# A change to a kernel

A Trainium2 kernel in raw Bass. Each change is traced through the code before it is run; then its result is given, and at the end why.

## The inputs

From the reference program:

~~~python
D_MODEL = 1024
BATCH = 1
SEQ = 512
DEPTH = 2
CHUNK = 64
Q_BLOCK = 128
DSA_Q_BLOCK = 64
ROPE_THETA = 10000.0
HEAD_DIM = 64
LN_EPS = 1e-5
DIFF_HEADS = 4
DIFF_V_DIM = 2 * HEAD_DIM
DSA_HEADS = 8
IDX_HEADS = 4
DSA_TOPK_MAX = 256
IDX_W_SCALE = (IDX_HEADS * HEAD_DIM) ** -0.5
FOX_HEADS = 8
N_BRANCH = 3
BRANCH_WIDTH = 512
N_EXPERTS = 32
N_GROUPS = 4
EXPERTS_PER_GROUP = N_EXPERTS // N_GROUPS
TOP_K = 2
D_EXPERT = 512
MOE_BLOCK = 128
DEEPNORM_ALPHA = (2 * DEPTH) ** 0.25
DEEPNORM_BETA = (8 * DEPTH) ** -0.25
DIFF_QK_WIDTH = DIFF_HEADS * 2 * HEAD_DIM
DIFF_V_WIDTH = DIFF_HEADS * DIFF_V_DIM
DSA_WIDTH = DSA_HEADS * HEAD_DIM
IDX_Q_WIDTH = IDX_HEADS * HEAD_DIM
FOX_WIDTH = FOX_HEADS * HEAD_DIM
IN_SPLITS = (DIFF_QK_WIDTH, DIFF_QK_WIDTH, DIFF_V_WIDTH,
             DSA_WIDTH, DSA_WIDTH, DSA_WIDTH,
             IDX_Q_WIDTH, HEAD_DIM, IDX_HEADS,
             FOX_WIDTH, FOX_WIDTH, FOX_WIDTH, FOX_HEADS,
             N_BRANCH * D_MODEL)
def setup_inputs(seed: int = 0) -> dict:
    key = jax.random.key(seed)
    ks = jax.random.split(key, 20)
    def nrm(k, shape, scale):
        return jax.random.normal(k, shape, jnp.float32) * scale
    x = nrm(ks[0], (BATCH, SEQ, D_MODEL), 1.0)
    offset = jax.random.randint(ks[1], (BATCH, 1), 0, SEQ, dtype=jnp.int32)
    positions = offset + jnp.arange(SEQ, dtype=jnp.int32)[None, :]
    return {
        'x': x,
        'positions': positions,
        'ln_in_g': 1.0 + nrm(ks[2], (D_MODEL,), 0.02),
        'ln_in_b': nrm(ks[3], (D_MODEL,), 0.02),
        'w_in': nrm(ks[4], (DEPTH, D_MODEL, IN_WIDTH), D_MODEL ** -0.5),
        'b_forget': 3.0 + nrm(ks[5], (DEPTH, FOX_HEADS), 0.5),
        'diff_lam': nrm(ks[6], (DEPTH, 4, HEAD_DIM), 0.1),
        'diff_norm_g': 1.0 + nrm(ks[7], (DEPTH, DIFF_V_DIM), 0.02),
        'w_br': nrm(ks[8], (DEPTH, N_BRANCH, BRANCH_WIDTH, D_MODEL),
                    BRANCH_WIDTH ** -0.5 * DEEPNORM_BETA),
        'w_o': nrm(ks[9], (DEPTH, D_MODEL, D_MODEL), D_MODEL ** -0.5 * DEEPNORM_BETA),
        'ln1_g': 1.0 + nrm(ks[10], (DEPTH, D_MODEL), 0.02),
        'ln1_b': nrm(ks[11], (DEPTH, D_MODEL), 0.02),
        'w_router': nrm(ks[12], (D_MODEL, N_EXPERTS), D_MODEL ** -0.5),
        'b_router': nrm(ks[13], (N_EXPERTS,), 0.01),
        'w_gate': nrm(ks[14], (DEPTH, N_EXPERTS, D_MODEL, D_EXPERT), D_MODEL ** -0.5),
        'w_up': nrm(ks[15], (DEPTH, N_EXPERTS, D_MODEL, D_EXPERT), D_MODEL ** -0.5),
        'w_down': nrm(ks[16], (DEPTH, N_EXPERTS, D_EXPERT, D_MODEL),
                      D_EXPERT ** -0.5 * DEEPNORM_BETA),
        'ln2_g': 1.0 + nrm(ks[17], (DEPTH, D_MODEL), 0.02),
        'ln2_b': nrm(ks[18], (DEPTH, D_MODEL), 0.02),
    }
def setup_inputs(seed=0):
    import zlib
    import numpy as np
    out = dict(_drawn_inputs(seed))
    spreads = {}
    factors = {'diff_norm_g': 3.552}
    for name, (base, spread) in spreads.items():
        noise = np.random.default_rng([zlib.crc32(name.encode()), seed]).standard_normal(out[name].shape)
        drawn = base * np.exp(spread * noise) if base else spread * noise
        out[name] = __import__('jax').numpy.asarray(drawn.astype(out[name].dtype))
    for name, factor in factors.items():
        out[name] = (out[name] * factor).astype(out[name].dtype)
    return out
~~~

## The kernel

This version passes the check below. Parts that the changes do not touch are left out, as marked.

~~~python
import math
from contextlib import ExitStack
import numpy as np
import concourse.bass as bass
from concourse import mybir
ALU = mybir.AluOpType
ACT = mybir.ActivationFunctionType
AX = mybir.AxisListType
F32 = mybir.dt.float32
BF16 = mybir.dt.bfloat16
I32 = mybir.dt.int32
F32R = mybir.dt.float32r
U32 = mybir.dt.uint32
P = 128
T = 512
NT = T // P
D = 1024
KD = D // P
DEPTH = 2
assert DEPTH == 2
HD = 64
# ... lines 22 to 32 left out
FE = DE // P
BW = 512
KB = BW // P
IDX_H = 4
W_IN = 8012
COL = dict(dq=0, dk=512, dv=1024, sq=1536, sk=2048, sv=2560, iq=3072, ik=3328, iw=3392,
           fq=3396, fk=3908, fv=4420, ff=4932, g=4940)
BRANCHES = ("f", "d", "s")
# ... lines 41 to 48 stand in the diff
NBLK = NEXP + NOV
EPT = NEXP
NTURN = NEXP // EPT
RING = 4
MRING = 3
XRING = RING + 8
PIECE = 4096
# ... lines 56 to 64 left out
UNIT = PIECE // 4
# ... lines 66 to 69 left out
class Signal:
    def __init__(self, book, name, sem, turns=NTURN):
        self.book, self.sem, self.turns = book, sem, turns
        self.total = book.totals.setdefault(name, dict(pre=0, layer=0, pair=0, tail=0, post=0, over=0))
        self.marks = book.marks.setdefault(name, {})
        self.n = dict.fromkeys(self.total, 0)
        book.live[name] = self.n
    def tick(self, key=None, by=1):
        s = self.book.scope
        self.n[s] += by
        if key is not None:
            self.marks[key] = (s, self.n[s])
        return by
# ... lines 83 to 96 left out
    def at(self, key, l=0, i=NTURN - 1):
        s, n = self.marks.get(key, ("pre", 0))
        return self.value(s, n, l, i)
    def start(self, l=0, i=0):
        return self.value(self.book.scope if self.book.scope == "pair" else "layer", 0, l, i)
    def now(self, l=0, i=NTURN - 1):
# ... lines 103 to 105 left out
        self.totals, self.marks, self.live, self.where, self.scope = {}, {}, {}, {}, "pre"
# ... lines 107 to 113 left out
        self.full = Signal(book, f"bank{b}", full)
        self.read = read
def trunk(nc, book, ins, out):
# ... lines 117 to 122 left out
    with ExitStack() as ctx:
# ... lines 124 to 127 left out
        ps = ctx.enter_context(nc.psum_tensor("ps", [P, 8, 512], F32))
        bank = [Bank(book, b, ps[:, b, :], ctx.enter_context(nc.semaphore(f"bank{b}_full")),
                     ctx.enter_context(nc.semaphore(f"bank{b}_read"))) for b in range(8)]
# ... lines 131 to 159 left out
        br = sb("br", [P, NEXP])
# ... lines 161 to 169 left out
        with nc.sbuf_tensor("scr_r", [P, 18176], F32R) as scr_r:
            pass
        scr = sb("scr", [P, 18176])
        qT = scr[:, 0:2048].rearrange("p (b t) -> p b t", t=T)
        kT = scr[:, 2048:4096].rearrange("p (b t) -> p b t", t=T)
# ... lines 175 to 178 left out
        oT_hi = scr_r[:, 10240:12288].rearrange("p (b t) -> p b t", t=T)
        oT_lo = scr_r[:, 0:2048].rearrange("p (b t) -> p b t", t=T)
        pbuf = scr[:, 12288:14336].rearrange("p (n j k) -> p n j k", n=2, j=2)
# ... lines 182 to 185 left out
        gate = ring[:, MRING, :].rearrange("p (c t) -> p c t", t=T)
# ... lines 187 to 191 left out
        ptb = scr[:, 14336:16384].rearrange("p (n w) -> p n w", n=2)
# ... lines 193 to 225 left out
        both = scr[:, RT + 816:RT + 880].bitcast(BF16).rearrange("p (t e) -> p t e", e=NEXP)
# ... lines 227 to 247 left out
        neg_max = [small[:, 0:2], small[:, 2:4]]
        psum_row = [small[:, 4:6], small[:, 6:8]]
        rcp = [small[:, 8:10], small[:, 10:12]]
        rcl = [small[:, 12:13], small[:, 13:14]]
        ssq = [small[:, 14:15], small[:, 15:16]]
# ... lines 253 to 291 left out
        max_ready = signal("max_ready")
        p_ready = signal("p_ready")
        ssq_ready = signal("ssq_ready")
        rms_ready = signal("rms_ready")
        o_rounded = signal("o_rounded")
# ... lines 297 to 346 left out
        units = [(name, q) for name in pieces if name[1:] != "br" and name[:2] != "wo"
# ... lines 348 to 382 left out
        def wait_unit_used(eng, name, q, l):
# ... lines 384 to 386 left out
            else:
                b = book.where.get(key, 0)
                eng.wait_ge(bank[b].full.sem, bank[b].full.at(key, l))
        last_reader = {"wo0": ("m", NT - 1, 0), "wo1": ("m", NT - 1, 1)}
        for b in BRANCHES:
            last_reader[b + "br"] = ("br", b, KD - 1)
        PIECES = [(0, 0), (0, 1)] + [p_ for e in range(1, EPT - 1) for p_ in ((e, 0), (e, 1), (e - 1, 2))]
        PIECES += [(EPT - 2, 2)] + [(EPT - 1, m) for m in range(3)]
        piece_no = {p_: n for n, p_ in enumerate(PIECES)}
        def expert_slot(e, m):
# ... lines 397 to 402 stand in the diff
            return (4, 6, 0, 2)[t] + half
        def h_bank(key, t, half):
            return c_bank(t, half) if key == "ln2" else 2 * (t % 2) + half
        def width(t):
            return (t + 1) * P
        def tile_of(n):
            return Q_ORDER[n % NT]
        def tok(t):
            return slice(t * P, (t + 1) * P)
        def two(q):
            return slice(2 * q * P, 2 * (q + 1) * P)
        def half_rows(q):
            return slice(64 * q, 64 * q + 64)
        with nc.Block() as block:
            def over_load(sp, one, j, b):
# ... lines 418 to 433 left out
            def overflow(eng, l, body):
# ... lines 435 to 437 left out
                before = eng.snap(blocks_before[eng.engine], min_val=0, max_val=NOV * DEPTH)
# ... lines 439 to 446 left out
            def _(sp):
# ... lines 448 to 458 left out
                for t in range(NT):
                    sp.dma_start(h[:, t, :], x[0, tok(t), :]).then_inc(x_land[t].sem, x_land[t].tick("x", 16))
# ... lines 461 to 468 left out
                with sp.Fori(0, DEPTH) as l:
                    book.scope = "layer"
                    one = bass.ds(l, 1)
                    def multiplied(key, i=NTURN - 1):
                        b = book.where.get(key, 0)
                        sp.wait_ge(bank[b].full.sem, bank[b].full.at(key, l, i))
# ... lines 475 to 507 left out
                    def expert_piece(n, key, cuts=1):
# ... lines 509 to 511 left out
                        for q in range(cuts):
                            part = slice(q * PIECE // cuts, (q + 1) * PIECE // cuts)
                            sp.dma_start(slots[s][:, part], src[:, part]).then_inc(land[s].sem, land[s].tick(key, 16))
# ... lines 515 to 535 left out
                    def gate_up_quarters(e, landed):
# ... lines 537 to 539 left out
                        for q in range(4):
                            cut = slice(q * UNIT, (q + 1) * UNIT)
# ... lines 542 to 555 left out
                    for q in range(4):
                        cut = slice(q * UNIT, (q + 1) * UNIT)
                        sp.dma_start(down_s[:, cut], w_down[one, last].rearrange("o q p c -> p (o q c)")[:, cut]).then_inc(
# ... lines 559 to 563 left out
                    for src, dst in zip((ln2_g, ln2_b), ln_params["ln2"]):
                        sp.dma_start(dst, src[one, :].rearrange("o c -> (o c)").partition_broadcast(P)).then_inc(
# ... lines 566 to 583 left out
                for t in range(NT):
                    sp.wait_ge(h_ready.sem, h_ready.at(("ln2", t), DEPTH - 1))
                    alone(sp)
                    sp.dma_start(out[0, tok(t), :], h[:, t, :]).then_inc(out_land.sem, out_land.tick(by=16))
                sp.wait_ge(out_land.sem, out_land.now())
                alone(sp)
            @block.tensor
            def _(pe):
                mm = nc.tensor.matmul
                turn = {"pj": 0}
                def free(b, l=0, i=0):
                    pe.wait_ge(bank[b].read, bank[b].full.now(l, i))
                def filled(ins, b, key):
                    book.where[key] = b
                    ins.then_inc(bank[b].full.sem, bank[b].full.tick(key))
                def in_sbuf(b, key, l=0, i=NTURN - 1):
                    pe.wait_ge(bank[b].read, bank[b].full.at(key, l, i))
# ... lines 601 to 641 left out
                def index_logits(l):
# ... lines 643 to 657 left out
                    for t in range(1, NT):
# ... lines 659 to 667 left out
                        for hd in range(IDX_H):
                            free(hd, l)
                            rows = slice(HD * (hd % 2), HD * (hd % 2) + HD)
# ... lines 671 to 674 left out
                def queries_keys_values(br, l):
# ... lines 676 to 679 left out
                    first = turn["pj"]
                    turn["pj"] += NT
                    for q in range(4):
                        w = unit(name, q, l)
                        for t in range(NT):
                            b = (first + t) % 4
                            if q == 0:
                                free(b, l)
                            for k in range(2):
                                ins = split_product(bank[b].t, hT(2 * q + k, tok(t)), w(k), q + k == 0, q + k == 4)
# ... lines 690 to 692 left out
                            ins.then_inc(unit_used.sem, unit_used.tick((name, q)))
                def attention(br, l):
                    if br == "f":
                        pe.wait_ge(cum_ready.sem, cum_ready.at("cum", l))
                    else:
                        pe.wait_ge(roped.sem, roped.at((br + "k", KB - 1), l))
                    if br == "s":
# ... lines 700 to 715 stand in the diff
                            if br == "f":
                                mm(o[:, 0:W], pick[:, 2 * p + j:2 * p + j + 1].to_broadcast([CROWS, P]), c_parts[:, 0:W], start=False, stop=True)
                            if not part:
                                ins = mm(o[:, 0:W], identb, keep[:, (t - 1) * T:(t - 1) * T + W], start=False,
                                         stop=True)
                            else:
                                ins = mm(o[:, t * P:W], identb, causal_mask if br == "f" else chunk_mask,
                                         start=False, stop=True, skip_group_check=True)
                            filled(ins, b, ("score", br, n, j))
                    def turn_probs(n):
                        t = tile_of(n)
                        pe.wait_ge(p_ready.sem, p_ready.at((br, n), l))
                        for j in range(1 if br == "d" else 2):
                            b = pt_bank(br, j)
                            free(b, l)
                            for k in range(t + 1):
                                ins = nc.tensor.transpose(bank[b].t[:, k * P:(k + 1) * P],
                                                          pbuf[:, n % 2, j, k * P:(k + 1) * P], ident)
                            filled(ins, b, ("pt", br, n, j))
                    def gate_half(n):
                        c, part = divmod(n, 2)
                        w = unit(br + "g" + str(c // 4), c % 4, l)
                        if part == 0:
                            free(6, l)
                        for k in range(part * KD // 2, (part + 1) * KD // 2):
                            ins = split_product(bank[6].t, w(k), hT(k), k == 0, k == KD - 1)
                        if part:
                            filled(ins, 6, ("g", br, c))
# ... lines 744 to 750 stand in the diff
                                ins = mm(bank[b].t[:, 0:P], ptb[:, n % 2, k * P:(k + 1) * P], v[:, k, tok(p)],
                                         start=(k == 0), stop=(k == t))
                        else:
                            for j in range(2):
# ... lines 755 to 761 stand in the diff
                        filled(ins, b, ("o", br, n))
                    def turn_normed(n):
# ... lines 764 to 782 stand in the diff
                    cut = slice(c * P, (c + 1) * P)
                    for k in parts:
                        if k == 0:
                            free(c % 4, l)
                        if c == 0 and k == 0:
                            pe.wait_ge(wbr_ready.sem, wbr_ready.at((br, KB - 1), l))
                            for n in ((NSTEP - NT - 2, NSTEP - NT - 1) if br == "d" else (NSTEP - NT - 1,)):
                                heads_rounded(br, n, l)
                        if c == 0 and k == KB - 1:
                            for n in ((NSTEP - 2, NSTEP - 1) if br == "d" else (NSTEP - 1,)):
                                heads_rounded(br, n, l)
                        ins = split_product(bank[c % 4].t, (wbr_hi(k)[:, cut], wbr_lo(br, k)[:, cut]),
                                            (oT_hi[:, k, :], oT_lo[:, k, :]), k == 0, k == KB - 1)
                    if KB - 1 in parts:
                        filled(ins, c % 4, ("br", br, c))
# ... lines 798 to 802 left out
                def output(l):
# ... lines 804 to 821 left out
                    before = slice(0, (NT - 1) * P)
# ... lines 823 to 879 left out
                def gate_up(n, slots, b, last_of=None, landed=last_gu):
                    wg, wu = cols(slots[0]), cols(slots[1])
                    for k in range(KD):
                        if last_of is not None and k % 2 == 0:
                            pe.wait_ge(landed[k // 2].sem, landed[k // 2].at("gu", last_of))
                        rows = xT[n][:, 2 * (k % (KD // 2)) + k // (KD // 2), :]
# ... lines 886 to 909 left out
                def expert_turn(l, i):
                    def piece_landed(e, m):
                        s, n = expert_slot(e, m), piece_no[e, m]
                        pe.wait_ge(land[s].sem, land[s].at(("first", SLOT_ORDER.index(s)), l) + 16 * TURN_OF[n])
# ... lines 914 to 987 left out
                for b in range(4, 8):
                    pe.sem_inc(bank[b].full.sem, bank[b].full.tick())
                    pe.sem_inc(bank[b].read, 1)
                pe.sem_inc(over_y.sem, over_y.tick())
                count_blocks(pe)
                with pe.Fori(0, DEPTH) as l:
# ... lines 994 to 1006 left out
                    for b in range(8):
                        pe.wait_ge(bank[b].read, bank[b].full.now(l))
# ... lines 1009 to 1019 left out
            def _(act):
                rope_n = [0]
                split = [0]
                def filled(b, key, l=0, i=NTURN - 1):
                    act.wait_ge(bank[b].full.sem, bank[b].full.at(key, l, i))
                def in_sbuf(b, key, l=0, i=NTURN - 1):
                    act.wait_ge(bank[b].read, bank[b].full.at(key, l, i))
                def copy(dst, b, src, scale=1.0):
                    nc.scalar.activation(dst, src, ACT.Copy, scale=scale).then_inc(bank[b].read, 1)
                def take_hT(key, l=0, tiles=range(NT)):
                    for t in tiles:
                        for half in range(2):
                            b = h_bank(key, t, half)
                            filled(b, (key, t, half), l)
                            nc.scalar.activation(hT_hi[:, 4 * half:4 * half + 4, tok(t)], bank[b].t.rearrange(
                                "p (k c) -> p k c", c=P), ACT.Copy).then_inc(hT_hi_ready.sem,
                                                                            hT_hi_ready.tick((key, t, half)))
                def split_to(last, l):
                    while split[0] <= unit_no[last]:
                        name, q = units[split[0]]
                        s = in_slot[name]
                        act.wait_ge(land[s].sem, land[s].start(l) if name == "idx" else land[s].at(name, l))
                        if split[0] >= 2:
                            wait_unit_used(act, *units[split[0] - 2], l)
                        nc.scalar.activation(unit_part(w_hi, name, q), raw_unit(name, q), ACT.Copy).then_inc(
                            hi_ready.sem, hi_ready.tick((name, q)))
                        split[0] += 1
                def split_first(when, l=0):
                    s = in_slot["idx"]
                    for q in range(2):
                        act.wait_ge(land[s].sem, land[s].at("idx " + when, l))
                        nc.scalar.activation(unit_part(w_hi, "idx", q), raw_unit("idx", q), ACT.Copy).then_inc(
                            hi_ready.sem, hi_ready.tick((when, q)))
                def take_z(key, l, scale=1.0, after=None):
# ... lines 1054 to 1059 left out
                    nc.scalar.activation(z[r % 2], bank[b].t, ACT.Copy, scale=scale).then_inc(
# ... lines 1061 to 1064 left out
                    ins.then_inc(bank[b].read, 1)
# ... lines 1066 to 1081 left out
                def exponents(l):
                    act.wait_ge(lam_prod.sem, lam_prod.at("lam", l))
                    nc.scalar.activation(lamw[:, 4:6], lamw[:, 2:4], ACT.Exp).then_inc(lam_exp.sem, lam_exp.tick("lam"))
                    act.wait_ge(ffe_ready.sem, ffe_ready.at("ffe", l))
                    nc.scalar.activation(ffe, ffe, ACT.Exp).then_inc(act_seq.sem, act_seq.tick("ffe"))
                def logarithm(l):
                    act.wait_ge(act_seq.sem, act_seq.at("ffe", l))
                    nc.scalar.activation(ffe, ffe, ACT.Ln, bias=1.0).then_inc(ffl_ready.sem, ffl_ready.tick("ffl"))
                def take_projections(br, l):
                    if br != "f":
                        for c in (KD - 2, KD - 1):
                            before = BRANCHES[BRANCHES.index(br) - 1]
# ... lines 1094 to 1108 left out
                    split_to((br + "g0", 0), l)
                    for t in range(NT):
                        b = book.where.get((br + "v", t), 0)
                        filled(b, (br + "v", t), l)
                        copy(v[:, t, :], b, bank[b].t)
                    split_to((br + "g0", 1), l)
                def round_branch_weight(br, k, l):
                    s = in_slot[br + "br"]
                    act.wait_ge(land[s].sem, land[s].at(br + "br", l))
# ... lines 1118 to 1167 stand in the diff
                    alone(act)
                    for c in range(KD):
                        nc.scalar.activation(gate[:, c, :], gate[:, c, :], ACT.Sigmoid).then_inc(
                            gate_ready.sem, gate_ready.tick((br, c)))
                        if c in (1, 3):
                            split_to(units[min(first + KD + c // 2, len(units) - 1)], l)
                def output_parts(l):
                    def round_weight(half, k):
                        name = f"wo{half}"
                        act.wait_ge(land[in_slot[name]].sem, land[in_slot[name]].at(name, l))
                        nc.scalar.activation(wo_hi(half, k), wo_raw(half, k), ACT.Copy).then_inc(
                            wo_rounded.sem, wo_rounded.tick((half, k)))
                    round_weight(0, 0)
                    for c in range(KD):
                        act.wait_ge(y_summed.sem, y_summed.at(c, l))
                        nc.scalar.activation(y_hi[:, c, :], y_sum, ACT.Copy).then_inc(
# ... lines 1184 to 1198 left out
                with act.Fori(0, DEPTH) as l:
# ... lines 1200 to 1210 left out
                    for t in range(1, NT):
                        for hd in range(IDX_H):
# ... lines 1213 to 1215 left out
                            nc.scalar.activation(relu[m % 2][:, 0:width(t)], bank[hd].t[:, 0:width(t)],
                                                 ACT.Relu).then_inc(bank[hd].read, 1)
# ... lines 1218 to 1223 left out
                    for t in range(NT):
# ... lines 1225 to 1229 left out
                        if t == NT - 2:
                            before = slice(0, (NT - 1) * P)
# ... lines 1232 to 1234 left out
                            nc.scalar.activation(aff[:, 0:NT - 1, :], bank[6].t[:, 0:(NT - 1) * NEXP].rearrange(
                                "p (t e) -> p t e", e=NEXP), ACT.Sigmoid).then_inc(bank[6].read, 1)
# ... lines 1237 to 1273 left out
            def _(dve):
                V = nc.vector
                split = [0]
                def link(ins, l=0, i=NTURN - 1, key=None):
                    ins.then_inc(dve_seq.sem, dve_seq.tick(key))
                    dve.wait_ge(dve_seq.sem, dve_seq.now(l, i))
                def filled(b, key, l=0, i=NTURN - 1):
                    dve.wait_ge(bank[b].full.sem, bank[b].full.at(key, l, i))
                def in_sbuf(b, key, l=0, i=NTURN - 1):
                    dve.wait_ge(bank[b].read, bank[b].full.at(key, l, i))
                def split_to(last, l):
                    while split[0] <= unit_no[last]:
                        name, q = units[split[0]]
                        dve.wait_ge(hi_ready.sem, hi_ready.at((name, q), l))
                        V.tensor_tensor(unit_part(w_lo, name, q), raw_unit(name, q),
                                        unit_part(w_hi, name, q).bitcast(F32), ALU.subtract).then_inc(
                            lo_ready.sem, lo_ready.tick((name, q)))
                        split[0] += 1
                def take_hT(key, t, l):
                    for half in range(2):
# ... lines 1294 to 1296 left out
                        V.tensor_tensor(hT_lo[:, dst[0], dst[1]], bank[b].t.rearrange("p (k c) -> p k c", c=P),
                                        hT_hi[:, dst[0], dst[1]].bitcast(F32), ALU.subtract).then_inc(bank[b].read, 1)
                    dve.wait_ge(bank[b].read, bank[b].full.at((key, t, 1), l))
                    dve.wait_ge(bank[b - 1].read, bank[b - 1].full.at((key, t, 0), l))
# ... lines 1301 to 1320 left out
                def normalise(key, t, l):
                    if t == 0:
                        landed = dict(ln0=ln0_land, ln1=ln_land, ln2=ln2_land)[key]
                        dve.wait_ge(landed.sem, landed.at(key, l))
                    if key == "ln2":
                        for half in range(2):
                            b, cut = c_bank(t, half), slice(half * 512, (half + 1) * 512)
                            V.scalar_tensor_tensor(h[:, t, cut], bank[b].t, moments[:, t, 0:1], ln_params[key][0][:, cut],
                                                   ALU.subtract, ALU.mult).then_inc(bank[b].read, 1)
                        for half in range(2):
                            in_sbuf(c_bank(t, half), ("c", t, half), l)
                    else:
                        link(V.scalar_tensor_tensor(h[:, t, :], h[:, t, :], moments[:, t, 0:1], ln_params[key][0],
                                                    ALU.subtract, ALU.mult), l)
                    dve.wait_ge(rstd_ready.sem, rstd_ready.at((key, t), l))
                    V.scalar_tensor_tensor(h[:, t, :], h[:, t, :], rstd[:, t:t + 1], ln_params[key][1],
                                           ALU.mult, ALU.add).then_inc(h_ready.sem, h_ready.tick((key, t)))
# ... lines 1338 to 1374 left out
                def rope(r, key, src_key, dst, l):
# ... lines 1376 to 1385 left out
                    dve.wait_ge(roped.sem, roped.now(l))
                def index_scores(l):
                    m = 0
                    for t in range(1, NT):
                        W = width(t)
# ... lines 1391 to 1405 left out
                def forget_sums(l):
# ... lines 1407 to 1411 left out
                    for part in range(3):
# ... lines 1413 to 1416 left out
                        V.tensor_copy(c_parts[32 * part:32 * part + 8, :], c_part).then_inc(
                            cum_ready.sem, cum_ready.tick("cum"))
                        dve.wait_ge(cum_ready.sem, cum_ready.now(l))
# ... lines 1420 to 1435 left out
                def attention(br, l):
                    first = unit_no[br + "g0", 0]
                    def row_max(n):
                        W = width(tile_of(n))
                        b = 2 * (n % 2)
                        filled(b, ("score", br, n, 0), l)
                        filled(b + 1, ("score", br, n, 1), l)
                        V.tensor_reduce(neg_max[n % 2], ps[:, b:b + 2, 0:W], AX.X, ALU.max, negate=True).then_inc(
                            max_ready.sem, max_ready.tick((br, n)))
                    def normalise(n):
                        W = width(tile_of(n))
                        b = 2 * (n % 2)
                        r = rcp[n % 2]
                        pb = [pbuf[:, n % 2, j, 0:W] for j in range(2)]
                        in_sbuf(b, ("score", br, n, 0), l)
                        in_sbuf(b + 1, ("score", br, n, 1), l)
                        link(V.reciprocal(r, psum_row[n % 2]), l)
                        if br == "d":
                            link(V.tensor_tensor(rcl[n % 2], r[:, 1:2], neg_lam, ALU.mult), l)
                            link(V.tensor_scalar(pb[1], pb[1], rcl[n % 2], None, ALU.mult), l)
                            V.scalar_tensor_tensor(pb[0], pb[0], r[:, 0:1], pb[1], ALU.mult, ALU.add).then_inc(
                                p_ready.sem, p_ready.tick((br, n)))
                        else:
                            for j in range(2):
                                V.tensor_scalar(pb[j], pb[j], r[:, j:j + 1], None, ALU.mult).then_inc(
                                    p_ready.sem, p_ready.tick((br, n)))
                    def take_probs(n):
                        W = width(tile_of(n))
                        filled(5, ("pt", br, n, 1), l)
                        if n >= 2:
                            filled(o_bank(br, n - 2), ("o", br, n - 2), l)
                        V.tensor_copy(ptb[:, n % 2, 512:512 + W], bank[5].t[:, 0:W]).then_inc(bank[5].read, 1)
                    def head_norm(n):
                        b = o_bank(br, n)
                        dve.wait_ge(rms_ready.sem, rms_ready.at(n, l))
                        filled(b, ("o", br, n), l)
                        V.scalar_tensor_tensor(onorm[n % 2], bank[b].t[:, 0:P], rms[n % 2], norm_g[:, :], ALU.mult,
                                               ALU.mult).then_inc(bank[b].read, 1)
                    def low_heads(m):
# ... lines 1475 to 1502 stand in the diff
                        V.tensor_tensor(y_lo[:, c, :], y_sum, y_hi[:, c, :].bitcast(F32),
                                        ALU.subtract).then_inc(y_ready.sem, y_ready.tick(("y", c)))
                    def low_weight(half, k):
                        dve.wait_ge(wo_rounded.sem, wo_rounded.at((half, k), l))
                        V.tensor_tensor(wo_lo(half, k), wo_raw(half, k), wo_hi(half, k).bitcast(F32),
                                        ALU.subtract).then_inc(wo_ready.sem, wo_ready.tick((half, k)))
                    for c in range(KD):
# ... lines 1510 to 1512 left out
                        V.tensor_tensor(last_prod, gate[:, c, :], bank[b].t, ALU.mult).then_inc(bank[b].read, 1)
# ... lines 1514 to 1520 left out
                        dve.wait_ge(y_summed.sem, y_summed.now(l))
# ... lines 1522 to 1524 left out
                def gated_sum(br, l):
                    first = unit_no[br + "g0", 0]
                    for c in range(KD):
# ... lines 1528 to 1533 left out
                        V.tensor_tensor(dst, gate[:, c, :], bank[b].t, ALU.mult).then_inc(bank[b].read, 1)
                        in_sbuf(b, ("br", br, c), l)
                        if br != BRANCHES[0]:
                            V.tensor_tensor(yT[:, c, :], yT[:, c, :], prod, ALU.add).then_inc(
                                y_ready.sem, y_ready.tick("y"))
                            dve.wait_ge(y_ready.sem, y_ready.now(l))
# ... lines 1540 to 1547 left out
                def route(l):
# ... lines 1549 to 1552 left out
                    def choose(a, b):
# ... lines 1554 to 1559 left out
                        dve.wait_ge(dve_seq.sem, dve_seq.now(l))
# ... lines 1561 to 1565 left out
                        dve.wait_ge(dve_seq.sem, dve_seq.now(l))
# ... lines 1567 to 1569 left out
                        dve.wait_ge(dve_seq.sem, dve_seq.now(l))
# ... lines 1571 to 1577 left out
                        dve.wait_ge(dve_seq.sem, dve_seq.now(l))
# ... lines 1579 to 1581 left out
                        dve.wait_ge(dve_seq.sem, dve_seq.now(l))
# ... lines 1583 to 1604 left out
                    dve.wait_ge(dve_seq.sem, dve_seq.now(l))
# ... lines 1606 to 1677 left out
                with dve.Fori(0, DEPTH) as l:
# ... lines 1679 to 1727 left out
                    def rows(e, i=0):
# ... lines 1729 to 1774 left out
            def _(pool):
# ... lines 1776 to 1834 left out
                with pool.Fori(0, DEPTH) as l:
# ... lines 1836 to 1864 left out
                    with pool.Fori(0, NTURN) as i:
                        book.scope = "pair"
                        def next_rows(e):
                            full = bank[e % 2].full
# ... lines 1869 to 1917 left out
    for part in range(3):
# ... lines 1919 to 1928 left out
def rows_together(w):
    depth, experts, rows, width = w.shape
# ... lines 1931 to 1938 left out
    book = Book()
# ... lines 1940 to 1949 left out
~~~

## The check

Each version is built for the chip and then run in the instruction-level simulator with its race detector on. The run must end, and the outputs must be finite and agree with the reference within bounds. A version can fail by a data race, a semaphore race, a deadlock, NaN or inf, wrong values, a read of memory that it has not written, or a refusal by the build. The simulator fills memory that was never written with NaN and refuses most reads of bytes that still belong to an earlier tile.

## Change 1, to the kernel above

~~~diff
--- before.py
+++ after.py
@@ -41,8 +41,9 @@
 WBR = dict(d=0, s=1, f=2)
 PAIRS = 4
 NSTEP = PAIRS * NT
+NDUO = NSTEP // 2
 Q_ORDER = (0, 3, 1, 2)
-BR_AT = (6, 8, 10, 12)
+BR_AT = (3, 4, 5, 6)
 CAP = 64
 NOV = (2 * T - 1) // CAP
 OVQ = (T - 1) // CAP
@@ -397,6 +398,9 @@
             return SLOT_OF[piece_no[e, m]]
         def o_bank(br, n):
             return (5, 7)[n % 2] if br == "d" else 7
+        def o_cols(br, n):
+            at = 0 if br == "d" else n % 2 * P
+            return slice(at, at + P)
         def pt_bank(br, j):
             return 4 if br == "d" else 4 + j
         def c_bank(t, half):
@@ -700,16 +704,23 @@
                         pe.wait_ge(keep_ready.sem, keep_ready.at("keep", l))
                     for t in range(NT):
                         in_sbuf(book.where[(br + "v", t)], (br + "v", t), l)
-                    def scores(n):
+                    def scores(duo):
+                        for n in duo:
+                            for j in range(2):
+                                free(2 * (n % 2) + j, l)
+                        for n in duo:
+                            p, t = n // NT, tile_of(n)
+                            for j in range(2):
+                                rows = slice(HD * j, HD * j + HD)
+                                mm(bank[2 * (n % 2) + j].t[:, 0:width(t)], qT[rows, p, tok(t)],
+                                   kT[rows, p, 0:width(t)], start=True,
+                                   stop=(br == "d" or (br == "s" and t == 0)))
+                        for n in duo:
+                            masks(n)
+                    def masks(n):
                         p, t = n // NT, tile_of(n)
                         W = width(t)
                         part = br != "s" or t == 0
-                        for j in range(2):
-                            free(2 * (n % 2) + j, l)
-                        for j in range(2):
-                            rows = slice(HD * j, HD * j + HD)
-                            mm(bank[2 * (n % 2) + j].t[:, 0:W], qT[rows, p, tok(t)], kT[rows, p, 0:W], start=True,
-                               stop=part and br != "f")
                         for j in range(2):
                             b = 2 * (n % 2) + j
                             o = bank[b].t
@@ -744,7 +755,9 @@
                     def values(n):
                         p, t = n // NT, tile_of(n)
                         b = o_bank(br, n)
-                        free(b, l)
+                        cut = o_cols(br, n)
+                        if br == "d" or n % 2 == 0:
+                            free(b, l)
                         if br == "d":
                             in_sbuf(pt_bank(br, 0), ("pt", br, n, 0), l)
                             for k in range(t + 1):
@@ -755,7 +768,7 @@
                                 in_sbuf(4 + j, ("pt", br, n, j), l)
                             for k in range(t + 1):
                                 for j in range(2):
-                                    ins = mm(bank[b].t[j * HD:(j + 1) * HD, 0:P],
+                                    ins = mm(bank[b].t[j * HD:(j + 1) * HD, cut],
                                              v[:, k, (2 * p + j) * HD:(2 * p + j + 1) * HD],
                                              ptb[:, n % 2, j * 512 + k * P:j * 512 + (k + 1) * P],
                                              start=(k == 0), stop=(k == t))
@@ -764,19 +777,29 @@
                         b = o_bank(br, n)
                         free(b, l)
                         filled(nc.tensor.transpose(bank[b].t[:, 0:P], onorm[n % 2], ident), b, ("on", n))
-                    for n in range(NSTEP + 4):
-                        if n < NSTEP:
-                            scores(n)
-                        if 2 <= n < NSTEP + 2:
-                            turn_probs(n - 2)
-                        if n < NSTEP:
-                            gate_half(n)
+                    def between(m, part):
+                        if m < NDUO:
+                            gate_half(2 * m + part)
                         else:
-                            widen(br, n - NSTEP, range(KB - 1), l)
-                        if 3 <= n < NSTEP + 3:
-                            values(n - 3)
-                        if br == "d" and n >= 4:
-                            turn_normed(n - 4)
+                            for c in (2 * part, 2 * part + 1):
+                                widen(br, c, range(KB - 1), l)
+                    for m in range(NDUO + 1):
+                        now, before, normed = ((2 * m - k, 2 * m - k + 1) for k in (0, 2, 4))
+                        if m < NDUO:
+                            scores(now)
+                        for part in range(2):
+                            if m >= 1:
+                                turn_probs(before[part])
+                            if part and br == "d" and m >= 2:
+                                for n in normed:
+                                    turn_normed(n)
+                            between(m, part)
+                        if m >= 1:
+                            for n in before:
+                                values(n)
+                    if br == "d":
+                        for n in (NSTEP - 2, NSTEP - 1):
+                            turn_normed(n)
                 def heads_rounded(br, n, l):
                     in_sbuf(o_bank(br, n), ("on", n) if br == "d" else ("o", br, n), l)
                 def widen(br, c, parts, l):
@@ -1118,50 +1141,62 @@
                     nc.scalar.activation(wbr_hi(k), wbr_raw(br, k), ACT.Copy).then_inc(
                         wbr_rounded.sem, wbr_rounded.tick((br, k)))
                 def round_heads(br, m, b):
-                    nc.scalar.activation(oT_hi[:, m // NT, tok(tile_of(m))], bank[b].t[:, 0:P], ACT.Copy).then_inc(
+                    nc.scalar.activation(oT_hi[:, m // NT, tok(tile_of(m))], bank[b].t[:, o_cols(br, m)], ACT.Copy).then_inc(
                         o_rounded.sem, o_rounded.tick((br, m)))
                 def attention(br, l):
                     first = unit_no[br + "g0", 0]
-                    for n in range(NSTEP + 4):
-                        if n < NSTEP:
-                            W = width(tile_of(n))
-                            act.wait_ge(max_ready.sem, max_ready.at((br, n), l))
-                            if n >= 2:
-                                for j in range(1 if br == "d" else 2):
-                                    filled(pt_bank(br, j), ("pt", br, n - 2, j), l)
-                            for j in range(2):
-                                b = 2 * (n % 2) + j
-                                nc.scalar.activation(pbuf[:, n % 2, j, 0:W], bank[b].t[:, 0:W], ACT.Exp,
-                                                     bias=neg_max[n % 2][:, j:j + 1],
-                                                     accum_out=psum_row[n % 2][:, j:j + 1]).then_inc(bank[b].read, 1)
-                        if 2 <= n < NSTEP + 2:
-                            m = n - 2
-                            b = pt_bank(br, 0)
-                            filled(b, ("pt", br, m, 0), l)
-                            if m >= 2:
-                                filled(o_bank(br, m - 2), ("o", br, m - 2), l)
-                            copy(ptb[:, m % 2, 0:width(tile_of(m))], b, bank[b].t[:, 0:width(tile_of(m))])
-                        if n < NSTEP and n % 2:
-                            filled(6, ("g", br, n // 2), l)
-                            copy(gate[:, n // 2, :], 6, bank[6].t)
-                        if 3 <= n < NSTEP + 3:
-                            m = n - 3
-                            b = o_bank(br, m)
-                            filled(b, ("o", br, m), l)
-                            if br == "d":
-                                nc.scalar.activation(bank[b].t[:, P:2 * P], bank[b].t[:, 0:P], ACT.Square,
-                                                     accum_out=ssq[m % 2]).then_inc(ssq_ready.sem, ssq_ready.tick(m))
-                            else:
-                                round_heads(br, m, b)
-                        if br == "d" and n >= 4:
-                            m = n - 4
-                            b = o_bank(br, m)
-                            filled(b, ("on", m), l)
+                    def exps(n):
+                        W = width(tile_of(n))
+                        act.wait_ge(max_ready.sem, max_ready.at((br, n), l))
+                        if n >= 2:
+                            for j in range(1 if br == "d" else 2):
+                                filled(pt_bank(br, j), ("pt", br, n - 2, j), l)
+                        for j in range(2):
+                            b = 2 * (n % 2) + j
+                            nc.scalar.activation(pbuf[:, n % 2, j, 0:W], bank[b].t[:, 0:W], ACT.Exp,
+                                                 bias=neg_max[n % 2][:, j:j + 1],
+                                                 accum_out=psum_row[n % 2][:, j:j + 1]).then_inc(bank[b].read, 1)
+                    def take_probs(m):
+                        b = pt_bank(br, 0)
+                        filled(b, ("pt", br, m, 0), l)
+                        if m >= 2:
+                            filled(o_bank(br, m - 2), ("o", br, m - 2), l)
+                        copy(ptb[:, m % 2, 0:width(tile_of(m))], b, bank[b].t[:, 0:width(tile_of(m))])
+                    def heads(m):
+                        b = o_bank(br, m)
+                        filled(b, ("o", br, m), l)
+                        if br == "d":
+                            nc.scalar.activation(bank[b].t[:, P:2 * P], bank[b].t[:, 0:P], ACT.Square,
+                                                 accum_out=ssq[m % 2]).then_inc(ssq_ready.sem, ssq_ready.tick(m))
+                        else:
                             round_heads(br, m, b)
-                        if n in BR_AT:
-                            round_branch_weight(br, BR_AT.index(n), l)
-                        if n < NSTEP and n % 2:
-                            split_to(units[first + min(n // 2 + 2, KD - 1)], l)
+                    def normed_heads(m):
+                        b = o_bank(br, m)
+                        filled(b, ("on", m), l)
+                        round_heads(br, m, b)
+                    for m in range(NDUO + 1):
+                        now, before, normed = ((2 * m - k, 2 * m - k + 1) for k in (0, 2, 4))
+                        for part in range(2):
+                            if m >= 1:
+                                take_probs(before[part])
+                            if m < NDUO:
+                                exps(now[part])
+                        if br == "d" and m >= 2:
+                            for n in normed:
+                                normed_heads(n)
+                        if m < NDUO:
+                            filled(6, ("g", br, m), l)
+                            copy(gate[:, m, :], 6, bank[6].t)
+                        if m >= 1:
+                            for n in before:
+                                heads(n)
+                        if m in BR_AT:
+                            round_branch_weight(br, BR_AT.index(m), l)
+                        if m < NDUO:
+                            split_to(units[first + min(m + 2, KD - 1)], l)
+                    if br == "d":
+                        for n in (NSTEP - 2, NSTEP - 1):
+                            normed_heads(n)
                 def gates(br, l):
                     first = unit_no[br + "g0", 0]
                     in_sbuf(6, ("g", br, KD - 1), l)
@@ -1475,28 +1510,34 @@
                         b = o_bank(br, m)
                         at = m // NT, tok(tile_of(m))
                         dve.wait_ge(o_rounded.sem, o_rounded.at((br, m), l))
-                        V.tensor_tensor(oT_lo[:, at[0], at[1]], bank[b].t[:, 0:P], oT_hi[:, at[0], at[1]].bitcast(F32),
+                        V.tensor_tensor(oT_lo[:, at[0], at[1]], bank[b].t[:, o_cols(br, m)], oT_hi[:, at[0], at[1]].bitcast(F32),
                                         ALU.subtract).then_inc(bank[b].read, 1)
                     def low_branch_weight(k):
                         dve.wait_ge(wbr_rounded.sem, wbr_rounded.at((br, k), l))
                         V.tensor_tensor(wbr_lo(br, k), wbr_raw(br, k), wbr_hi(k).bitcast(F32), ALU.subtract).then_inc(
                             wbr_ready.sem, wbr_ready.tick((br, k)))
-                    late = 5 if br == "d" else 4
-                    for n in range(NSTEP + late):
-                        if n < NSTEP:
-                            row_max(n)
-                        if n >= late:
-                            low_heads(n - late)
-                        if n - 1 in BR_AT:
-                            low_branch_weight(BR_AT.index(n - 1))
-                        if 1 <= n < NSTEP + 1:
-                            normalise(n - 1)
-                        if br != "d" and 2 <= n < NSTEP + 2:
-                            take_probs(n - 2)
-                        if br == "d" and 3 <= n < NSTEP + 3:
-                            head_norm(n - 3)
-                        if 2 <= n < NSTEP and n % 2 == 0:
-                            split_to(units[first + min(n // 2 + 1, KD - 1)], l)
+                    for m in range(NDUO + 2):
+                        now, before, done = ((2 * m - k, 2 * m - k + 1) for k in (0, 2, 4))
+                        for part in range(2):
+                            if m < NDUO:
+                                row_max(now[part])
+                            if part == 0 and br != "d" and 1 <= m < NDUO + 1:
+                                take_probs(before[0])
+                            if br == "d" and m >= 2:
+                                head_norm(done[part])
+                        if m < NDUO:
+                            normalise(now[0])
+                        if br != "d" and 1 <= m < NDUO + 1:
+                            take_probs(before[1])
+                        if m >= 2:
+                            for n in done:
+                                low_heads(n)
+                        if m < NDUO:
+                            normalise(now[1])
+                        if m - 1 in BR_AT:
+                            low_branch_weight(BR_AT.index(m - 1))
+                        if 1 <= m < NDUO:
+                            split_to(units[first + min(m + 1, KD - 1)], l)
                 def last_sum(br, l):
                     def low(c):
                         dve.wait_ge(y_rounded.sem, y_rounded.at(c, l))
~~~

### Trace

**1. Hunks.**
- H1: adds `NDUO = 8`; `BR_AT` becomes (3,4,5,6), counted in duos.
- H2: `o_cols` gives columns `n % 2 * P` of bank 7 for f and s, column 0 for d.
- H3: PE `scores(duo)` frees banks 0 to 3, issues four score matmuls, then `masks(n)`.
- H4: `values` frees its bank only for d or even n.
- H5: value matmuls write `cut`.
- H6: PE loop over duos m = 0..8: scores, turn_probs, turn_normed, between, values.
- H7: ACT `round_heads` reads `o_cols`; ACT loop regrouped.
- H8: DVE `low_heads` reads `o_cols`; DVE loop regrouped over m = 0..9.

**2. Bank protocol.** `free(b)` waits `read >= full.now`. `filled` ticks `full` once. Each fill has one `read` increment: the exp (banks 0 to 3), the copy (4, 5, 6), and for bank 7 `low_heads` or `head_norm`.

**3. Score flags (H3).** The old stop was `part and br != "f"`, true for d, and for s at t = 0. The new expression gives the same values. Each score has its own bank, so moving `masks` later puts no second `start=True` into an open group. This closes.

**4. Branch f runs first. Issue orders.**
- PE, duo m: scores(2m, 2m+1), tp(2m-2), gate_half(2m), tp(2m-1), gate_half(2m+1), values(2m-2), values(2m-1).
- ACT, duo m: take(2m-2), exps(2m), take(2m-1), exps(2m+1), gate copy, heads(2m-2), heads(2m-1), split_to.
- DVE, duo m: row_max(2m), take(2m-2), row_max(2m+1), normalise(2m), take(2m-1), low_heads(2m-4), low_heads(2m-3), normalise(2m+1), split_to.

**5. Does f deadlock at m = 0 or 1?**
- m = 0: scores(0,1), row_max 0 and 1, exps 0 and 1, normalise 0 and 1, gate group 0 and its copy all proceed.
- m = 1: scores(2,3) need the exps of 0 and 1, which are done. tp(0) needs p_ready(0), which is done. ACT take(0) frees bank 4 and DVE take(0) frees bank 5, so tp(1) proceeds.
- DVE normalise(2) needs exps(2), which needs row_max(2) and pt(0); both come earlier.
- DVE take(1) needs tp(1), behind gate_half(2), whose unit (g0,1) was split before attention.
- values(0) frees bank 7 and needs take(0); values(1) needs take(1).

No cycle appears.

**6. f at m = 2 and at the end.** values(2) frees bank 7 and needs low_heads(0) and (1). DVE issues these in its m = 2 after take(3). take(3) waits pt(3) and o(1), both issued on PE before values(2). low_heads(0) needs ACT heads(0) from ACT m = 1. At m = 8 `widen` c = 0 waits `heads_rounded(br, 11)`, met by low_heads(11) in DVE m = 7, and wbr_ready(3), issued in DVE m = 7 (m - 1 = 6). f and s are free of deadlock on the printed lines.

**7. Bank 7 shared by a duo (H2, H4, H5, H7, H8).** Do the two values of a duo overlap with readers? At m = 1:
- values(0): `free(7)`, writes columns 0:128, tick ("o", f, 0).
- values(1): `if br == "d" or n % 2 == 0: free(b, l)` is false, so there is no wait on `bank[7].read`. Its only waits are `in_sbuf(4 + j, ("pt", br, 1, j))`. It writes columns 128:256 of bank 7 on partitions 0:64 and 64:128, all four quadrants. tile_of(1) = 3, so that is 4 × 2 = 8 matmuls.
- ACT heads(0): `filled(b, ("o", br, m), l)` waits only for o(0), then `round_heads` reads bank 7 columns 0:128 on all partitions.

Is that read ordered against values(1)? ACT's earlier waits in m = 1 are pt(0), pt(1), max_ready(2), max_ready(3) and ("g", f, 1). All those PE ticks precede values(0). max_ready(3) comes from DVE row_max(3), which has seen only scores and pt(0). Nothing makes ACT wait for o(1) before heads(0). In the other direction, values(1) waits on bank 4's read by ACT take(1), which precedes heads(0), and on DVE take(1). Neither follows heads(0).

So the ACT read of bank 7 and the PE write of bank 7 are unordered. The Trainium skill, page "PSUM — Partial Sum Buffer", states that two engines on one bank and quadrant at once raise a collision even at disjoint columns, and that guards must go by bank rather than by address. The timing favours overlap: o(0) ticks just as values(1) begins. This is a PSUM bank conflict, present in every duo of f and s.

**8. A second pair in bank 7.** DVE low_heads(0) waits `o_rounded` (f,0) and reads columns 0:128. ACT heads(1) reads columns 128:256. Before low_heads(0), DVE take(3) waits o(1), which orders it after the PE write, but nothing orders it against ACT heads(1). In time, take(3) also needs tp(3), which needs ACT take(2), issued after heads(1); issue is not completion, though bank 4's read by take(2) gates tp(3). This pair is far less exposed than step 7.

**9. Accumulation bits in bank 7.** values(1) starts with `start=True`, clearing bits over the bank for its quadrants. The group of values(0) is already closed, and the same page says only bits are cleared, not data. The values stay right.

**10. Bank 7 read count.** Two ticks per duo, two low_heads increments. `heads_rounded(br, 11)` needs count through 11; low_heads run in order on DVE after ACT's rounding. `free(7)` at even n covers both. The count agrees.

**11. pbuf, ptb, small buffers.** exps(n) waits pt(n-2) before overwriting pbuf. take(m) waits o(m-2) before overwriting ptb. row_max(n) rewrites neg_max[n % 2] after scores(n), whose `free` waited on exps(n-2). psum_row: exps(n) follows pt(n-2), which follows normalise(n-2). These close.

**12. Branch d.** PE m = 1 ends with values(0) on bank 5 and values(1) on bank 7. PE m = 2: tp(2), gate, tp(3), turn_normed(0,1), gate, values(2,3).
- turn_normed(0) frees bank 5 and needs head_norm(0), DVE m = 2 after row_max(4). It waits rms_ready, produced in lines left out.
- tp(3) needs ACT take(2) and p_ready(3), both available.
- values(2) frees bank 5 and needs low_heads(0), DVE m = 2 after normalise(4), which needs exps(4). low_heads(0) needs normed_heads(0), after exps(5); exps(5) needs row_max(5), behind head_norm(0) only.
- At the tail, DVE m = 9 runs head_norm(14,15), PE turn_normed(14,15), ACT normed_heads, DVE low_heads.
- `onorm[n % 2]`: head_norm(n) waits o(n), whose `free` followed low_heads(n-2), after the transpose read.

The pool engine's part between `ssq_ready` and `rms_ready` is left out. No cycle shows in the printed lines.

**13. Weight splits.** ACT m splits up to unit m+2; DVE m, from m = 1, up to m+1; gate_half at duo m+1 needs unit m+1, split by DVE at the end of m, or before attention for unit 1. ACT's split of m+2 waits for unit m to be used, done in PE duo m. This is consistent.

**14. Weighing.** No deadlock, illegal operand or wrong value was found. The first fault is step 7: in branch f of layer 0, ACT heads(0) reads bank 7 with no ordering against the PE writes of values(1) in the same bank and quadrants. The missing order exists on every schedule. A pass would require detection by bytes only with no overlap flagged. The forecast is a data race in the form of a PSUM bank conflict.

Verdict before the run: it fails with a data race (chance of passing: 22 in 100).

### Result

The version failed with a data race.

~~~text
PsumBankConflict: PSUM bank conflict (core 0): Activation READ(ps) and the earlier PE WRITE(ps) both use PSUM bank 7, partitions 0-31, and nothing orders them: the earlier instruction is PE instruction #525 and engine Activation is only synchronized with PE instructions through #518.
Prior Instruction I-1779 :  PE Matmult out=[dt.float32@ps_set+3712:[[4096, 64], [1, 128]]] in=[dt.float32@scr_set+15744:[[18176, 128], [1, 128]], dt.float32@scr_set+5632:[[18176, 128], [1, 64]]] start_tensor_calc=False stop_tensor_calc=True tile_size=(128, 64) tile_position=(0, 0) 
Current Instruction I-7597 : ACT Activation wait:S[bank7_full]>=R[Activation_tmp_7594] out=[dt.float32r@scr_r_set+10240:[[18176, 128], [1, 128]]] in=[dt.float32@ps_set+3584:[[4096, 128], [1, 128]], 0, 1, 0] func=ActivationFunctionType.Copy  update:S[o_rounded]++1
~~~

## Trying a fix

Step 7 found this: heads(0) reads bank 7 after PE #518, o(0), while #525 is among the eight matmuls of values(1). ACT must await the duo's last fill. Step 8's unordered ACT and DVE reads need the same cure: low_heads must await the duo's last rounding.

~~~diff
--- before.py
+++ after.py
@@ -399,4 +399,6 @@
         def o_bank(br, n):
             return (5, 7)[n % 2] if br == "d" else 7
+        def o_last(br, n):
+            return n if br == "d" else n | 1
         def o_cols(br, n):
             at = 0 if br == "d" else n % 2 * P
@@ -1165,5 +1167,5 @@
                     def heads(m):
                         b = o_bank(br, m)
-                        filled(b, ("o", br, m), l)
+                        filled(b, ("o", br, o_last(br, m)), l)
                         if br == "d":
                             nc.scalar.activation(bank[b].t[:, P:2 * P], bank[b].t[:, 0:P], ACT.Square,
@@ -1510,5 +1512,5 @@
                         b = o_bank(br, m)
                         at = m // NT, tok(tile_of(m))
-                        dve.wait_ge(o_rounded.sem, o_rounded.at((br, m), l))
+                        dve.wait_ge(o_rounded.sem, o_rounded.at((br, o_last(br, m)), l))
                         V.tensor_tensor(oT_lo[:, at[0], at[1]], bank[b].t[:, o_cols(br, m)], oT_hi[:, at[0], at[1]].bitcast(F32),
                                         ALU.subtract).then_inc(bank[b].read, 1)
~~~

ACT now reads bank 7 only after both value groups, and DVE only after both ACT reads; `free` then holds the next duo's writes. values(1) waits on nothing that follows heads(0), and heads(1) follows it directly, so no cycle appears. No count changes, and branch d keeps its waits. The remaining risk is a hidden conflict in branch d or in left-out Pool lines, which the first failure could have masked. Chance of passing: 84 in 100.

The patched version passed the check.

The run confirms the patched version, which was not run on a chip. The patch cures the fault and gives up only overlap inside a duo; bank 7 stays shared. The phrase "Step 8's unordered ACT and DVE reads" in the text of the try is false for step 8's pair: `normalise(4)` already ordered it. The `low_heads` wait is needed only at the tail, for steps 14 and 15, and no run tested it alone.

## Why change 1 failed

The rule is in the Trainium skill, "PSUM — Partial Sum Buffer": two engines on one bank and quadrant collide even at disjoint columns. Where the two accesses overlap in time, a chip raises the collision error, and colliding reads mostly return wrong data.

The original called `free(b, l)` before every `values(n)`, so PE waited for `low_heads(n - 1)`, which follows ACT's rounding, before it wrote bank 7 again.

The trace in hindsight. Step 7 decided it: pair, bank, the count of 8 matmuls and the rule all match the message. Step 8 is false where it says that nothing orders `low_heads(0)` against `heads(1)`. DVE `normalise(4)` comes before `low_heads(0)` and waits for the `read` increments of `exps(4)`, which ACT's in-order queue runs after `heads(1)`. `take_probs(3)` gives a second chain through `turn_probs(3)` and ACT `take_probs(2)`.

By the printed lines such a pair is open only at the tail, which step 8 missed: at DVE m = 9 `low_heads(14)` waits only for `o_rounded` of step 14, and nothing orders it against `heads(15)` or `values(15)`. The check stopped before that point. The patched version closes it: `low_heads(14)` waits for `o_rounded` of step 15.

Step 2's list of `read` increments holds for f and s only: in branch d, bank 5 takes the outputs of even steps, and `head_norm` and `low_heads` increment its `read`, not the copy.

The result settles step 14's doubt: between two engines in PSUM, the checker guards by bank and quadrant, not by bytes.

Left-out lines carried step 4 (f runs first), step 5 (the DVE split of unit (g0,1) before attention) and step 13 (`unit`, `wait_unit_used`). In step 12, "the pool engine's part" guesses who produces `rms_ready`.

To carry over. When a change packs two matmul outputs into different columns of one PSUM bank and drops the wait that frees the bank between them, check that every ScalarE or VectorE access to that bank is ordered, one way or the other, against every matmul into the same quadrants, and that the accesses of those two engines are ordered against each other. Disjoint columns in the same bank and quadrant do not separate engines.
